# A Hyena and SGU block, MLP, convolution module and HGRN layer

A Trainium2 kernel in raw Bass, and a series of changes to it. Each change is traced through the code, then its result is given.

The kernel carries 256 tokens of width 2048 through several layers, with features on the 128 partitions and 16 tiles in XR. Python code first builds one instruction list per engine: `op` and `dma` append an entry and return a token, a semaphore with the count it will reach, and later entries wait on such tokens. Weight halves stream through a DMA ring, and the operands of the weight matmuls are split into a high and a low float32r part; for the activations of several layers `lagged` does this up to two tiles behind the producer through four shared tmpA buffers. Products land in three rotating PSUM banks guarded by `main_free`, while other banks hold filters, statistics and head scores. Generators in `ticks` and closures in `later` queue further work between the matmul blocks.

## The inputs

The reference program's inputs, by name, type and shape:

~~~text
x: float32 [1, 256, 2048]
c: float32 [1, 2048]
w_ada: float32 [1, 2048, 12288]
b_ada: float32 [1, 12288]
w_in: float32 [1, 2048, 9216]
b_in: float32 [1, 9216]
sgu_ln_g: float32 [1, 1024]
sgu_ln_b: float32 [1, 1024]
sgu_w: float32 [1, 8, 128, 128]
sgu_b: float32 [1, 8, 128]
hy_conv_w: float32 [1, 3, 3072]
hy_conv_b: float32 [1, 3072]
hy_w1: float32 [1, 33, 64]
hy_b1: float32 [1, 64]
hy_w2: float32 [1, 64, 64]
hy_b2: float32 [1, 64]
hy_freq: float32 [1, 64]
hy_w3: float32 [1, 64, 4096]
hy_skip: float32 [1, 2, 1024]
w_branch_a: float32 [1, 1024, 2048]
w_branch_b: float32 [1, 1024, 2048]
w_o: float32 [1, 2048, 2048]
b_o: float32 [1, 2048]
ln1_g: float32 [1, 2048]
ln1_b: float32 [1, 2048]
w_m1: float32 [1, 2048, 8192]
b_m1: float32 [1, 8192]
w_m2: float32 [1, 8192, 2048]
b_m2: float32 [1, 2048]
ln2_g: float32 [1, 2048]
ln2_b: float32 [1, 2048]
positions_2: int32 [1, 256]
conv_norm_2: float32 [1, 2048]
conv_w_in_2: float32 [1, 2048, 6144]
conv_dw_2: float32 [1, 31, 2048]
conv_dw_b_2: float32 [1, 2048]
conv_ln_g_2: float32 [1, 2048]
conv_ln_b_2: float32 [1, 2048]
conv_w_out_2: float32 [1, 2048, 2048]
hgrn_norm_2: float32 [1, 2048]
hgrn_w_in_2: float32 [1, 2048, 10240]
hgrn_lb_fwd_2: float32 [2, 2048]
hgrn_lb_bwd_2: float32 [2, 2048]
hgrn_o_norm_2: float32 [1, 128]
hgrn_w_out_2: float32 [1, 2048, 2048]
diff_norm_2: float32 [0, 2048]
diff_w_in_2: float32 [0, 2048, 8192]
diff_q_norm_2: float32 [0, 128]
diff_k_norm_2: float32 [0, 128]
diff_lam_q1_2: float32 [0, 128]
diff_lam_k1_2: float32 [0, 128]
diff_lam_q2_2: float32 [0, 128]
diff_lam_k2_2: float32 [0, 128]
diff_sub_norm_2: float32 [0, 256]
diff_w_out_2: float32 [0, 2048, 2048]
fnet_norm_2: float32 [0, 2048]
fnet_w_in_2: float32 [0, 2048, 4096]
fnet_group_w_2: float32 [0, 8, 256, 256]
fnet_w_out_2: float32 [0, 2048, 2048]
~~~

## The kernel

This version passes the check below. Parts that the changes do not touch are left out, as marked.

~~~python
import math
from collections import deque
from contextlib import ExitStack
import numpy as np
import concourse.bass as bass
from concourse import mybir
F32 = mybir.dt.float32
F32R = mybir.dt.float32r
U8 = mybir.dt.uint8
ACT = mybir.ActivationFunctionType
ALU = mybir.AluOpType
P = 128
T = 256
D = 2048
ALPHA = 2.0 ** 0.25
RING = 4
NSPLIT = 4
NTRIPLE = 9
NEARLY = 3
ZH, ZU, ZV, ZG = 16, 0, 8, 40
def columns():
    at, off = {}, 0
    for name, n in (("c", 16), ("b_ada", 96), ("b_in", 72), ("sgu_ln_g", 8), ("sgu_ln_b", 8),
                    ("hy_conv_w", 72), ("hy_conv_b", 24), ("hy_skip", 16), ("b_o", 16),
                    ("ln1_g", 16), ("ln1_b", 16), ("b_m1", 64), ("b_m2", 16), ("ln2_g", 16), ("ln2_b", 16),
                    ("conv_norm_2", 16), ("conv_dw_2", 31 * 16), ("conv_dw_b_2", 16), ("conv_ln_g_2", 16),
                    ("conv_ln_b_2", 16), ("hgrn_norm_2", 16), ("hgrn_lb_fwd_2", 32), ("hgrn_lb_bwd_2", 32),
                    ("hgrn_o_norm_2", 1)):
        at[name] = (off, n)
        off += n
    return at, off
COLS, NCOLS = columns()
def shape_constants():
    f = np.float32
    L = T
# ... lines 36 to 60 left out
class Program:
    def __init__(self, nc, sem):
        self.nc = nc
        self.sem = sem
        self.queue = {e: [] for e in ("PE", "ACT", "DVE", "POOL", "SP")}
        self.now = {}
        self.count = {}
        self.phase("p0")
    def phase(self, name):
        for e in ("PE", "ACT", "DVE", "POOL"):
            self.now[e] = self.sem(f"{name}_{e}")
            self.count[self.now[e].name] = 0
    def op(self, engine, fn, *waits, signal=True):
        token = None
        if signal:
            s = self.now[engine]
            self.count[s.name] += 1
            token = (s, self.count[s.name])
        self.queue[engine].append((flat(waits), fn, token and (token[0], 1)))
        return token
    def dma(self, engine, sem, out, in_, *waits):
        self.count[sem.name] = self.count.get(sem.name, 0) + 16
        token = (sem, self.count[sem.name])
        self.queue[engine].append((flat(waits), lambda e: e.dma_start(out, in_), (sem, 16)))
        return token
    def emit(self, engine, eng):
# ... lines 87 to 97 left out
def flat(waits):
    out = []
    for w in waits:
        if w is None:
            continue
        if isinstance(w, list):
            out += flat(w)
        else:
            out.append(w)
    return out
def build(nc, d, out):
    ctx = ExitStack()
    with ctx:
        _build(nc, ctx, d, out)
def _build(nc, ctx, d, out):
    def sb(name, shape, dt=F32):
        return ctx.enter_context(nc.sbuf_tensor(name, shape, dt))
    def sem(name):
        return ctx.enter_context(nc.semaphore(name))
# ... lines 117 to 121 left out
    with nc.sbuf_tensor("Ah", [P, 16, T], F32R) as Ah, nc.sbuf_tensor("Al", [P, 16, T], F32R) as Al:
        pass
    AF = sb("AF", [P, 2, 4096])
    with nc.sbuf_tensor("Bh", [P, 32, T], F32R) as Bh, nc.sbuf_tensor("Bl", [P, 32, T], F32R) as Bl:
        pass
    BF = sb("BF", [P, 64, T])
    XR = sb("XR", [P, 16, T])
# ... lines 129 to 135 left out
    ps = [ctx.enter_context(nc.psum_tensor(f"ps{i}", [P, 512], F32)) for i in range(8)]
    def col(name, i=0):
        o = COLS[name][0] + i
        return vec[:, o:o + 1]
# ... lines 140 to 146 left out
    KC = [k_tok, t_ones]
    order = []
    def stream(name, n, parts=(0, 1)):
        for part in parts:
            order.append((name, n, part))
# ... lines 152 to 183 left out
    arrived, slot_of, half_ready, half_free = {}, {}, {}, {}
    def load():
        while ring_free and st["dma"] < len(order):
            j = st["dma"]
            name, n, part = order[j]
            i, freed = ring_free.popleft()
            slot_of[j] = i
            arrived[j] = dma("SP", s_ring[i], ring[i][:], d[name][n][:, 8 * part:8 * part + 8, :], freed)
            st["dma"] += 1
    def split_upto(i):
        while st["split"] <= min(i, len(order) - 1):
            h = st["split"]
            load()
            if h not in arrived or (h >= NSPLIT and (h - NSPLIT) not in half_free):
                return
            src = ring[slot_of[h]][:]
            hi, lo = wh[h % NSPLIT], wl[h % NSPLIT]
            freed = half_free.get(h - NSPLIT)
            t1 = op("ACT", lambda e, hi=hi, src=src: e.copy(hi[:], src), arrived[h], freed)
            t2 = op("DVE", lambda e, hi=hi, lo=lo, src=src: e.tensor_tensor(lo[:], src, hi[:].bitcast(F32), ALU.subtract),
                    arrived[h], t1, freed)
            half_ready[h] = [t1, t2]
            ring_free.append((slot_of[h], [t1, t2]))
            st["split"] += 1
            load()
# ... lines 209 to 211 left out
    def run_later(part):
        if part == 0:
            todo = list(later)
            del later[:]
            for f in todo:
                f()
            for g in tasks:
                next(g, None)
        for g in list(ticks):
            if next(g, 0) == 0:
                ticks.remove(g)
    def flush():
        while later:
            todo = list(later)
            del later[:]
            for f in todo:
                f()
    def mm_block(dst, kind, rhs, first, last, *waits, halves_of=(0, 1), hold=None):
# ... lines 230 to 254 left out
        return tok
    def split_operand(hi, lo, src, *waits, low="POOL"):
        t1 = op("ACT", lambda e: e.copy(hi, src), *waits)
        t2 = op(low, lambda e: e.tensor_tensor(lo, src, hi.bitcast(F32), ALU.subtract), t1)
        return [t1, t2]
    main_free = [None, None, None]
    st["bank"] = 0
    def bank():
        st["bank"] = (st["bank"] + 1) % 3
        return st["bank"]
    tmp_free = [None] * 4
    st["tmp"] = 0
    def tmp():
        st["tmp"] = (st["tmp"] + 1) % 4
        return st["tmp"]
    def lagged(hi, lo, ready, low, *free):
        pend = []
        def high(i, x, t):
            pend[i][2] = op("ACT", lambda e: e.copy(hi(i), tmpA[x][:]), t, *free)
        def rest(i, x, t):
            ready[i] = tmp_free[x] = [t, op(low(i), lambda e: e.tensor_tensor(
                lo(i), tmpA[x][:], hi(i).bitcast(F32), ALU.subtract), t, *free)]
        def push(i, x, t):
            pend.append([i, x, t])
            if i >= 1:
                high(*pend[i - 1])
            if i >= 2:
                rest(*pend[i - 2])
            if i == 15:
                high(*pend[15])
                rest(*pend[14])
                rest(*pend[15])
        return push
    Ahi, Alo = lambda i: Ah[:, i, :], lambda i: Al[:, i, :]
    def Bop(ready, base=0):
        return lambda k: (Bh[:, base + k, :], Bl[:, base + k, :], ready[base + k])
    def Aop(ready):
        return lambda k: (Ah[:, k, :], Al[:, k, :], ready[k])
# ... lines 293 to 302 left out
    def ada_load():
        j = ada["at"]
        if j >= 192:
            return
        i = j % len(ada_slots)
        ada_here[j] = dma("SP", s_ada[i], ada_slots[i], d["w_ada"][j // 2].rearrange("p a b -> p (a b)")[
            :, 1024 * (j % 2):1024 * (j % 2) + 1024], ada_free[i])
        ada["at"] += 1
    def ada_add(acc):
        j = ada["n"]
        w = ada_slots[j % len(ada_slots)]
        k = j % 16
        if k == 0:
            t = op("DVE", lambda e: e.tensor_scalar(acc, w, cnd[:, 0:1], None, ALU.mult), ada_here[j],
                   t_cond, ada["read"].get(id(acc)))
        else:
            t = op("DVE", lambda e: e.scalar_tensor_tensor(acc, w, cnd[:, k:k + 1], acc, ALU.mult, ALU.add),
                   ada_here[j], ada["last"][id(acc)])
        ada["last"][id(acc)] = ada_free[j % len(ada_slots)] = t
        ada["n"] += 1
        if k == 15:
            g = j // 16
            def reduce():
                bk = bank()
                for c in range(8):
                    tp = op("PE", lambda e, c=c: e.matmul(ps[bk][:, c:c + 1], acc[:, c * P:c * P + P], ones[:, 0, 0:1],
                                                          start=True, stop=True), t, main_free[bk], KC, signal=c == 7)
                ada["read"][id(acc)] = tp
                o = COLS["b_ada"][0] + 8 * g
                main_free[bk] = ada["mod"] = op("DVE", lambda e: e.tensor_tensor(
                    mod[:, 8 * g:8 * g + 8], ps[bk][:, 0:8], vec[:, o:o + 8], ALU.add), tp, KC)
            later.append(reduce)
    def ada_next(acc, upto):
        if ada["n"] < upto:
            ada_load()
            ada_add(acc)
# ... lines 339 to 352 left out
    def filter_loads(names):
        for name in names:
            dst = {"k_dft": dft, "k_feats": feats, "hy_w1": w1, "hy_w2": w2, "hy_b": hb, "hy_w3": w3,
                   "k_window": win}[name]
            fw[name] = dma("SP", s_f[name], dst, d[name], t_cond if name == "k_dft" else None)
    kscr = nc.dram_tensor("kscr", [2, 4, P, 1024], F32, kind="Internal").ap()
    TWO_PI = 2.0 * math.pi
# ... lines 360 to 362 left out
    MAGIC = 12582912.0
    def sine_layer(dst, pre, bcol, *waits):
        t = op("DVE", lambda e: e.tensor_scalar(ha, pre, hb[:, bcol:bcol + 1], hb[:, 2:3], ALU.add, ALU.mult), *waits)
        rel = t
        t = op("DVE", lambda e: e.tensor_scalar(hn, ha, 1.0 / TWO_PI, MAGIC, ALU.mult, ALU.add), t)
        t = op("DVE", lambda e: e.tensor_scalar(hn, hn, MAGIC, None, ALU.subtract), t)
        for c in (C1, C2, C3):
            t = op("DVE", lambda e, c=c: e.scalar_tensor_tensor(ha, hn, -c, ha, ALU.mult, ALU.add), t)
        t = op("DVE", lambda e: e.tensor_scalar(ha, ha, 3.1415925, -3.1415925, ALU.min, ALU.max), t)
        return op("ACT", lambda e: e.activation(dst, ha, ACT.Sin), t), rel
    def filters():
# ... lines 374 to 388 left out
        def windowed():
            t, tt, n, b, u = pend.pop(0)
            free[u] = op("DVE", lambda e: e.tensor_tensor(
                hw[:, tt, n * 512:n * 512 + 512], ps[b][:], win[:, tt, (n % 2) * 512:(n % 2) * 512 + 512],
                ALU.mult), t, fw["k_window"])
            done.append(free[u])
        for tt in range(2):
            for n in range(8):
                b = 3 + i % 3
                t = op("PE", lambda e, tt=tt, n=n, b=b: e.matmul(ps[b][:], h2[:, tt * P:tt * P + P],
                                                                 w3[:, n * 512:n * 512 + 512], start=True, stop=True),
                       t2, free[i % 3], fw["hy_w3"])
                if pend:
                    windowed()
                pend.append((t, tt, n, b, i % 3))
                i += 1
                yield
        windowed()
        yield
        hsd = [[], []]
        over = []
        tms = [win[:, 0, 0:512], win[:, 0, 512:1024], win[:, 1, 0:512], win[:, 1, 512:1024]]
        for c in range(4):
            for tt in range(2):
                f = hw[:, tt, c * 512:c * 512 + 512]
                g = hw[:, tt, 2048 + c * 512:2048 + c * 512 + 512]
                tm = tms[(2 * c + tt) % 4]
                ta = op("DVE", lambda e, f=f, g=g, tm=tm: e.tensor_tensor(tm, f, g, ALU.subtract), done[-1],
                        over[-4:-3])
                tb = op("POOL", lambda e, f=f, g=g: e.tensor_tensor(f, f, g, ALU.add), ta)
                tc = op("ACT", lambda e, g=g, tm=tm: e.copy(g, tm), tb)
                hsd[c // 2] += [tb, tc]
                over.append(tc)
            yield
        ksb = BFf[:, 0:2048].rearrange("p (u x) -> p u x", u=2)
        kfree = [None, None]
        free = [list(free)] * 3
        i = 0
        for o in range(2):
            for q in range(4):
                u = (4 * o + q) % 2
                parts = []
                for ri in range(2):
                    b = 3 + i % 3
                    for m in range(2):
                        for tt in range(2):
                            src = hw[:, tt, ri * 2048 + o * 1024 + q * 256:ri * 2048 + o * 1024 + q * 256 + 256]
                            t = op("PE", lambda e, b=b, m=m, tt=tt, ri=ri, src=src: e.matmul(
                                ps[b][:, m * 256:m * 256 + 256], dft[:, 2 * ri + tt, m * P:m * P + P], src,
                                start=tt == 0, stop=tt == 1), [hsd[o], free[i % 3], fw["k_dft"]] if m + tt == 0 else [],
                                signal=(m + tt == 2))
                    free[i % 3] = op("ACT", lambda e, b=b, u=u, ri=ri: e.copy(
                        ksb[:, u, ri * 512:ri * 512 + 512], ps[b][:]), t, kfree[u], done[-1])
                    parts.append(free[i % 3])
                    i += 1
                    yield
                kfree[u] = dma("POOL", s_scr[u], kscr[o, q], ksb[:, u, :], parts)
        filters.done = [kfree[0], kfree[1], free]
        filters.stored = kfree[1]
    accs = [AF[:, 0, 1024 * i:1024 * i + 1024] for i in range(2)]
    s_x = sem("s_x")
    filter_loads(("k_feats", "hy_w1", "hy_w2", "hy_b"))
    fg = None
    for j in range(7):
        ada_load()
    for j in range(64):
        if ada["at"] < 64:
            ada_load()
        if j == 1:
            filter_loads(("hy_w3",))
        if j == 3:
            filter_loads(("k_window",))
        if j == 12:
            filter_loads(("k_dft",))
            t_mask = dma("SP", sem("s_mask"), maskf, d["k_masks"])
        if j == 30:
            t_mask = op("DVE", lambda e: e.tensor_copy(masks[:], maskf), t_mask)
        if j == 40:
            t_x = dma("SP", s_x, XR[:].rearrange("p a b -> p (a b)"), d["x"])
        ada_add(accs[(j // 16) % 2])
        if j == 1:
            fg = filters()
        if fg:
            next(fg, None)
        if j == 52:
            load()
        if j == 58:
            split_upto(NSPLIT - 1)
        if j % 16 == 3:
            flush()
    flush()
    for _ in fg:
        pass
    ada_slots[:], ada_free[:], s_ada[:] = ada_slots[6:], ada_free[6:], s_ada[6:]
    t_mod1 = op("DVE", lambda e: e.tensor_scalar(mod[:, 16:32], mod[:, 16:32], 1.0, None, ALU.add), ada["mod"])
    acc1 = XR[:, 4:8, :].rearrange("p a b -> p (a b)")
    acc2 = misc[:, 2048:3072]
    pr.phase("p1")
    split_upto(NSPLIT - 1)
    ada_load()
    h_ready = {}
    push = lagged(Ahi, Alo, h_ready, lambda i: "POOL" if i % 3 == 1 else "DVE")
    for k in range(16):
        i = tmp()
        if k % 4 == 3:
            t = op("ACT", lambda e, k=k, i=i: e.activation(tmpA[i][:], XR[:, k, :], ACT.Identity, bias=mod[:, k:k + 1],
                                                           scale=mod[:, 16 + k:17 + k]), t_x, t_mod1, tmp_free[i])
        else:
            t = op("DVE", lambda e, k=k, i=i: e.tensor_scalar(tmpA[i][:], XR[:, k, :], mod[:, 16 + k:17 + k],
                                                              mod[:, k:k + 1], ALU.mult, ALU.add), t_x, t_mod1,
                   tmp_free[i])
        push(k, i, t)
    zh = lambda i: BF[:, i, :]
    uu = lambda i: BF[:, 24 + i, :]
    vv = lambda i: BF[:, 32 + i, :]
    gate = lambda i: BF[:, 40 + i, :] if i < 24 else XR[:, i - 16, :]
    pad = [misc[:, 2048 + 260 * i:2048 + 260 * i + 258] for i in range(2)]
    padz = [op("DVE", lambda e, i=i, c=c: e.memset(pad[i][:, c:c + 1], 0.0), t_mask) for i in range(2) for c in (0, 257)]
    pad_free = [None, None]
    zh_ready, u_ready, v_ready, g_ready = {}, {}, {}, {}
    BI = lambda n: col("b_in", n)
    filt_free = filters.done
    def conv_chain(i, src, taps, dst, bias_ap, *waits):
        w = [col("hy_conv_w", 24 * j + i) for j in range(3)]
        t = op("DVE", lambda e: e.tensor_scalar(dst, src[:, 0:256], w[0], bias_ap, ALU.mult, ALU.add), *waits)
        for j in (1, 2):
            t = op("DVE", lambda e, j=j: e.scalar_tensor_tensor(dst, src[:, j:j + 256], w[j], dst, ALU.mult, ALU.add), t)
        return t
    ut = misc[:, 2600:3112].rearrange("p (a c) -> p a c", a=2)
# ... lines 518 to 522 left out
    t_h_all = [h_ready[i] for i in range(16)]
    def hyena():
        k_free = t_h_all
        ut_free = yr_free = None
# ... lines 527 to 580 left out
    def ln_mean(i, n, row, tile, bankap, ready, free, out):
        out["mean"] = op("PE", lambda e: e.matmul(bankap, ones[:, row, :], tile, start=i == 0, stop=i == n - 1),
                         ready, KC, free)
    sm = sb("sm", [P, 16])
    t_eps = [op("DVE", lambda e, j=j, v=v: e.memset(sm[:, j:j + 1], v)) for j, v in enumerate((1e-5, 1e-6))]
    def square_sums(bk, i, n, row, sq, *waits):
        return op("PE", lambda e: e.matmul(ps[bk][:, 0:256], ones[:, row, :], sq, start=i == 0, stop=i == n - 1), *waits)
    def rsqrt_rows(bk, scale, eps, dst, *waits):
        eps = sm[:, 0:1] if eps == 1e-5 else sm[:, 1:2]
        t = op("ACT", lambda e: e.activation(dst, ps[bk][:, 0:256], ACT.Sqrt, scale=scale, bias=eps), t_eps, *waits)
        yield
        rsqrt_rows.done = op("DVE", lambda e: e.reciprocal(dst, dst), t)
    def layer_norm(group, tiles, n, gs, row, eps, sq, stat, mean, vb, t_mean, ready, var_free, after):
        sqf = [None, None]
        subs = []
        for g in range(n // gs):
            ap = group(g)
            sa = sq[g % 2]
            bc = mean.unsqueeze(1).to_broadcast([P, gs, T])
            ts = op("DVE", lambda e, ap=ap, bc=bc: e.tensor_tensor(ap, ap, bc, ALU.subtract), t_mean,
                    [ready[i] for i in range(g * gs, g * gs + gs)])
            subs.append(ts)
            tq = op("ACT", lambda e, ap=ap, sa=sa: e.activation(sa.rearrange("p (a b) -> p a b", a=gs), ap, ACT.Square),
                    ts, sqf[g % 2])
            for i in range(gs):
                t = square_sums(vb, g * gs + i, n, row, sa[:, i * T:i * T + T], tq, var_free)
            sqf[g % 2] = t
            if (g * gs) % 4 == 0:
                yield
        layer_norm.mean_free = subs[-1]
        yield from rsqrt_rows(vb, 1.0, eps, stat, t, subs)
        layer_norm.var_free = t = rsqrt_rows.done
        for i in range(n):
            t2 = op("DVE", lambda e, i=i: e.tensor_tensor(tiles(i), tiles(i), stat, ALU.mult), t, subs[i // gs], sqf)
            after(i, t2)
            if i % 4 == 3:
                yield
        layer_norm.stat_free = t2
# ... lines 619 to 624 left out
    vstat = {}
    def sgu():
        vn = {}
        def after(i, t):
            vn[i] = op("DVE", lambda e: e.tensor_scalar(vv(i), vv(i), col("sgu_ln_g", i), col("sgu_ln_b", i),
                                                        ALU.mult, ALU.add), t)
# ... lines 631 to 717 left out
    for n in range(16):
        bk = bank()
        ya, yb = ps[bk][:, 0:256], ps[bk][:, 256:512]
        mm_block(ya, "w_ab", Aop(ab), True, True, main_free[bk], halves_of=(0,))
        t = mm_block(yb, "w_ab", Aop(ab), True, True, halves_of=(1,))
        x, y = tmp(), tmp()
        t1 = op("DVE", lambda e, x=x, ya=ya, n=n: e.tensor_tensor(tmpA[x][:], ya, gate(n), ALU.mult), t, g_ready[n],
                tmp_free[x])
        t2 = op("DVE", lambda e, y=y, yb=yb, n=n: e.tensor_tensor(tmpA[y][:], yb, gate(16 + n), ALU.mult),
                g_ready[16 + n], tmp_free[y])
        main_free[bk] = t2
        t3 = op("DVE", lambda e, x=x, y=y: e.tensor_tensor(tmpA[x][:], tmpA[x][:], tmpA[y][:], ALU.add), t1, t2)
        tmp_free[y] = t3
        m_ready[n] = tmp_free[x] = split_operand(Bh[:, n, :], Bl[:, n, :], tmpA[x][:], t3, ab_all)
        ada_next(acc1 if ada["n"] < 144 else acc2, 160)
    flush()
    t_x = dma("POOL", sem("s_x2"), XR[:].rearrange("p a b -> p (a b)"), d["x"], t2, sgu.done, hyena.bfree[7],
              ada["read"][id(acc1)])
    xr_ready = {}
    def residual(kind, rhs, n, blocks, scale, bias, alpha, *waits):
        bk = bank()
        dst = ps[bk][:, 0:256]
        for i in range(blocks):
            t = mm_block(dst, kind, rhs[i], i == 0, i == blocks - 1, main_free[bk])
        x = tmp()
        if bias is None:
            t = op("ACT", lambda e: e.activation(tmpA[x][:], dst, ACT.Identity, scale=scale), t, tmp_free[x], list(waits[1:]))
        else:
            t = op("ACT", lambda e: e.activation(tmpA[x][:], dst, ACT.Identity, scale=scale, bias=bias), t,
                   tmp_free[x], list(waits[1:]))
        main_free[bk] = t
        t = op("DVE", lambda e: e.scalar_tensor_tensor(XR[:, n, :], XR[:, n, :], alpha, tmpA[x][:], ALU.mult, ALU.add),
               t, waits[0])
        tmp_free[x] = xr_ready[n] = t
    lnst = {}
    mean_ap = ps[7][:, 0:256]
# ... lines 754 to 756 left out
    rstd = statb[:, 0:256]
    def mean_later(n, free, tile=xt, ready=xr_ready):
        later.append(lambda: ln_mean(n, 16, 2, tile(n), mean_ap, ready[n], free, lnst))
    for n in range(16):
# ... lines 761 to 771 left out
    def after1(i, t):
        x = tmp()
        if i % 2:
            t1 = op("DVE", lambda e: e.tensor_scalar(tmpA[x][:], XR[:, i, :], gp[:, i:i + 1], gp[:, 16 + i:17 + i],
                                                     ALU.mult, ALU.add), t, t_gp, tmp_free[x])
        else:
            t1 = op("ACT", lambda e: e.activation(tmpA[x][:], XR[:, i, :], ACT.Identity, scale=gp[:, i:i + 1],
                                                  bias=gp[:, 16 + i:17 + i]), t, t_gp, tmp_free[x])
        xr_ready[i] = t1
        push1(i, x, t1)
# ... lines 782 to 784 left out
    def late_gain():
        for i in range(16):
            xr_ready[i] = op("POOL", lambda e, i=i: e.tensor_scalar(XR[:, i, :], XR[:, i, :], col("ln1_g", i),
                                                                    col("ln1_b", i), ALU.mult, ALU.add), xr_ready[i])
            yield
# ... lines 790 to 819 left out
    flush()
    def square(i, ready, free):
        k = i % 2
        tq = op("ACT", lambda e: e.activation(lsq[0][:, k * T:k * T + T], XR[:, i, :], ACT.Square), ready,
                square.free[k])
        square.free[k] = lnst["mean"] = square_sums(7, i, 16, 2, lsq[0][:, k * T:k * T + T], tq, free)
    square.free = [None, None]
    def rms(gain, ready, a_free):
        for _ in rsqrt_rows(7, 1.0, 1e-6, rstd, lnst["mean"], layer_norm.stat_free):
            pass
        t = rms.bank_free = rsqrt_rows.done
        made = {}
        push = lagged(Ahi, Alo, made, lambda i: "POOL" if i % 3 == 1 else "DVE", a_free)
        for i in range(16):
            x = tmp()
            t2 = op("DVE", lambda e, i=i, x=x: e.scalar_tensor_tensor(tmpA[x][:], XR[:, i, :], col(gain, i),
                                                                    rstd, ALU.mult, ALU.mult), t,
                    tmp_free[x], ready[i])
            push(i, x, t2)
        return made
    def after2(i, t):
        xr_ready[i] = op("ACT", lambda e: e.activation(XR[:, i, :], XR[:, i, :], ACT.Identity, scale=col("ln2_g", i),
                                                       bias=col("ln2_b", i)), t)
        square(i, xr_ready[i], layer_norm.mean_free)
    for _ in layer_norm(xg, xt, 16, 4, 2, 1e-5, lsq, rstd, mean_ap, 6, lnst["mean"], xr_ready,
                        layer_norm.var_free, after2):
        pass
    pr.phase("p6")
    a_ready = rms("conv_norm_2", xr_ready, b_free)
    cpad = [misc[:, 2048 + 288 * i:2048 + 288 * i + 286] for i in range(2)]
    cacc = [misc[:, 2624 + 256 * i:2880 + 256 * i] for i in range(2)]
    pacc = [misc[:, 3136 + 256 * i:3392 + 256 * i] for i in range(2)]
    NTMP = 6
    ptmp = [misc[:, 3648 + 256 * i:3904 + 256 * i] for i in range(NTMP)]
    pt_free = [None] * NTMP
    st["pt"] = 0
    NPOOL = 14
    cz = [op("DVE", lambda e, i=i, c=c: e.memset(cpad[i][:, c:c + 15], 0.0), xr_ready[15]) for i in range(2)
          for c in (0, 271)]
    cz += [rms.bank_free]
    cp_free = [None, None]
    y_ready, sz_ready = {}, {}
    def taps(n, tv):
        cp, ca, pa, o = cpad[n % 2], cacc[n % 2], pacc[n % 2], BF[:, n, :]
        tap = lambda j: col("conv_dw_2", 16 * j + n)
        free = cp_free[n % 2]
        nd = 31 - NPOOL
# ... lines 867 to 869 left out
        for step in range(steps):
# ... lines 871 to 880 left out
            for j in range(nd * step // steps, nd * (step + 1) // steps):
                if j == 0:
                    acc[0] = op("DVE", lambda e: e.tensor_scalar(o, cp[:, 0:256], tap(0), col("conv_dw_b_2", n),
                                                                 ALU.mult, ALU.add), tv, b_free)
                elif j == 1:
                    acc[1] = op("DVE", lambda e: e.tensor_scalar(ca, cp[:, 1:257], tap(1), None, ALU.mult), tv, free)
                else:
                    a = ca if j % 2 else o
                    acc[j % 2] = op("DVE", lambda e, a=a, j=j: e.scalar_tensor_tensor(
                        a, cp[:, j:j + 256], tap(j), a, ALU.mult, ALU.add), acc[j % 2])
            if step == steps - 1:
                ta = op("DVE", lambda e: e.tensor_tensor(o, o, ca, ALU.add), acc[0], acc[1])
                y_ready[n] = cp_free[n % 2] = op("POOL", lambda e: e.tensor_tensor(o, o, pa, ALU.add), ta, tp)
            yield
        yield
        yield
        ln_mean(n, 16, 2, o, mean_ap, y_ready[n], rms.bank_free, lnst)
    c_ready = {}
    def conv_norm():
        for _ in range(4):
            yield
        yield from layer_norm(lambda g: BF[:, 4 * g:4 * g + 4, :], lambda i: BF[:, i, :], 16, 4, 2, 1e-6, lsq,
                              rstd, mean_ap, 6, lnst["mean"], y_ready, layer_norm.var_free,
                              c_ready.__setitem__)
    for n in n_cv:
        bk = bank()
        dst = ps[bk][:, 0:256]
        t = mm_block(dst, "conv_w_in_2", Aop(a_ready), True, True, main_free[bk])
        if 16 <= n < 32:
            xb = tmp()
            t_sig = op("ACT", lambda e, xb=xb, dst=dst: e.activation(tmpA[xb][:], dst, ACT.Sigmoid), t, tmp_free[xb])
            main_free[bk] = t_sig
        elif n < 16:
            t = op("DVE", lambda e, cp=cpad[n % 2], dst=dst, xb=xb: e.tensor_tensor(cp[:, 15:271], dst, tmpA[xb][:],
                                                                                  ALU.mult),
                   t, t_sig, cp_free[n % 2], cz)
            main_free[bk] = tmp_free[xb] = t
            ticks.append(taps(n, t))
        else:
            xs = tmp()
            t = op("ACT", lambda e, xs=xs, dst=dst: e.activation(tmpA[xs][:], dst, ACT.Sigmoid), t, tmp_free[xs])
            main_free[bk] = tmp_free[xs] = sz_ready[n - 32] = op("DVE", lambda e, n=n, xs=xs, dst=dst: e.tensor_tensor(
                BF[:, n - 16, :], tmpA[xs][:], dst, ALU.mult), t, b_free)
            if n == 32 + NTRIPLE + 1:
                ticks.append(conv_norm())
    for g in ticks:
        for _ in g:
            pass
    del ticks[:]
    t_cv_done = st["done"]
    y_norm = c_ready
    c_ready = {}
    push = lagged(lambda i: Bl[:, i, :], lambda i: Bl[:, 16 + i, :], c_ready, lambda i: "POOL" if i % 3 == 1 else "DVE",
                  b_free)
    made = {}
    for i in range(18):
        if i < 16:
            x = tmp()
            made[i] = x, op("ACT", lambda e, i=i, x=x: e.activation(
                tmpA[x][:], BF[:, i, :], ACT.Silu, scale=col("conv_ln_g_2", i), bias=col("conv_ln_b_2", i)), y_norm[i],
                tmp_free[x])
        if 1 <= i <= 16:
            x, t = made[i - 1]
            t = op("DVE", lambda e, i=i - 1, x=x: e.tensor_tensor(tmpA[x][:], tmpA[x][:], BF[:, 16 + i, :], ALU.mult), t,
                   sz_ready[i - 1])
            push(i - 1, x, t)
    def add_to_x(n, dst, t):
        return op("DVE", lambda e: e.tensor_tensor(XR[:, n, :], XR[:, n, :], dst, ALU.add), t, xr_ready[n])
    def add_residual(kind, rhs, n):
        bk = bank()
        dst = ps[bk][:, 0:256]
        t = mm_block(dst, kind, rhs, True, True, main_free[bk])
        main_free[bk] = xr_ready[n] = add_to_x(n, dst, t)
    a_ready = {}
    push8 = lagged(Ahi, Alo, a_ready, lambda i: "DVE", t_cv_done)
    def next_operand(n):
        square(n, xr_ready[n], [layer_norm.mean_free, layer_norm.var_free])
        x = tmp()
        push8(n, x, op("ACT", lambda e: e.activation(tmpA[x][:], XR[:, n, :], ACT.Copy, scale=col("hgrn_norm_2", n)),
                       xr_ready[n], tmp_free[x]))
    for n in range(16):
        add_residual("conv_w_out_2", lambda k: (Bl[:, k, :], Bl[:, 16 + k, :], c_ready[k]), n)
        later.append(lambda n=n: next_operand(n))
    flush()
# ... lines 965 to 982 left out
    t_e0 = [op("DVE", lambda e, u=u, k=k: e.memset(ecum[u][k][:, 0:1], 0.0), t_co_done) for u in range(2)
            for k in range(2)]
    szb = [misc[:, 3400:3656], misc[:, 3656:3912], misc[:, 0:256]]
    osq = [misc[:, 4000 + 256 * u:4256 + 256 * u] for u in range(2)]
    ost = [misc[:, 4600 + 256 * u:4856 + 256 * u] for u in range(2)]
    oraw = [misc[:, 5120 + 256 * u:5376 + 256 * u] for u in range(2)]
    vraw = misc[:, 256:512]
    vraw_free = [t_rms]
    sig = [misc[:, 1024:1536], misc[:, 1536:2048]]
    slot = lambda u, i, n=1: BF[:, (16 if u == 0 else 48) + i:(16 if u == 0 else 48) + i + n, :].rearrange(
        "p a b -> p (a b)")
    z_free = [t_rms] * 3
    free = {(n, u): t_co_done for n in ("k", "q", "e", "E", "o") for u in range(2)}
    sig_free = t_co_done
    bank_last = {b: t_rms for b in (3, 4, 5, 6, 7)}
    o_ready = {}
    halvings = (128, 64, 32, 16, 8, 4, 2, 1, 0)
    def head(hd, r):
        u = hd % 2
        q = slot(u, 0)
        kk = [slot(u, 1), slot(u, 2)]
        E = [slot(u, 6, 2), slot(u, 8, 2)]
        Kp = [slot(u, 10 + i) for i in range(3)]
        Qp = [slot(u, 13 + i) for i in range(3)]
        A = slot(u, 4, 2).rearrange("p (a s t) -> p a s t", a=2, s=2)
        V = slot(u, 3)
        e_free = [None, free["E", u]]
        kq_free = [free["q", u]] * 3
        diff, made, score, done = {}, {}, {}, []
        split = lambda ap, h: ap.rearrange("p (n s h) -> p n s h", s=2, h=h)
        def differences(li):
            h, v = halvings[li], li % 2
            nb = T // (2 * h)
            Ev = E[v].rearrange("p (k n s h) -> p k n s h", k=2, s=2, h=h)
# ... lines 1017 to 1025 left out
            diff[li] = free["e", u] = ts
        def scaled(li):
            h, w, v = halvings[li], li % 3, li % 2
            if not h:
                t = op("POOL", lambda e: e.tensor_tensor(Kp[w], kk[0], kk[1], ALU.add), r["k0"], r["k1"], kq_free[w])
                made[li] = Kp[w], q, [r["q"], t]
                free["k", u] = [t, made[li - 1][2]]
                return
            Ev = E[v].rearrange("p (k n s h) -> p k n s h", k=2, s=2, h=h)
            t = op("ACT", lambda e: e.activation(E[v], E[v], ACT.Exp), diff[li])
            tq = []
            for dst, src, k, s in ((Kp[w], kk[0], 0, 0), (Kp[w], kk[1], 1, 1), (Qp[w], q, 1, 0), (Qp[w], q, 0, 1)):
                tq.append(op("POOL", lambda e, dst=split(dst, h), src=split(src, h), k=k, s=s: e.tensor_tensor(
                    dst[:, :, s, :], src[:, :, s, :], Ev[:, k, :, s, :], ALU.mult), t, r["q"], r["k0"], r["k1"],
                    kq_free[w]))
            e_free[v] = free["E", u] = tq
            made[li] = Kp[w], Qp[w], tq
        def scores(li):
            h, b = halvings[li], 4 + li % 3
            Ku, Qu, tq = made[li]
            for s in range(2):
                x = 1 - s if h == 128 else s
                t = op("PE", lambda e, s=s, x=x, Ku=Ku, Qu=Qu: e.matmul(
                    ps[b][:, s * P:s * P + P], Ku[:, s * P:s * P + P], Qu[:, x * P:x * P + P], start=True, stop=True),
                    tq, bank_last[b])
            score[li] = kq_free[li % 3] = free["q", u] = t
        def place(li):
            h, b = halvings[li], 4 + li % 3
            if h == 128:
                t = op("ACT", lambda e: e.copy(slot(u, 5), ps[b][:, 0:256]), score[li], free["o", u])
            else:
                mk = masks[:, li - 1, :].unsqueeze(1).to_broadcast([P, 2, P])
                pv = ps[b][:, 0:256].rearrange("p (s t) -> p s t", s=2)
                t = op("DVE", lambda e: e.copy_predicated(A[:, 0, :, :], mk, pv), score[li], t_mask, done)
            done.append(t)
            bank_last[b] = t
        t_ln = op("ACT", lambda e: e.activation(E[0], E[0], ACT.Ln), r["f"])
        yield
        for k in range(2):
            r[f"e{k}"] = e_free[0] = op("DVE", lambda e, k=k: e.tensor_tensor_scan(
                ecum[u][k][:, 1:257], one_row, slot(u, 6 + k), 0.0, ALU.mult, ALU.add), t_ln, t_one, t_e0,
                free["e", u])
        LAG = 4
# ... lines 1069 to 1081 left out
                scaled(step - 1)
            if step < 8:
                differences(step)
            yield
        for tt in range(2):
            for s in range(2):
                t = op("PE", lambda e, tt=tt, s=s: e.matmul(
                    ps[3][:, tt * P:tt * P + P], V[:, s * P:s * P + P],
                    A[:, 0 if s == tt else 1, s, :], start=s == 0, stop=s == 1), r["v"], done, bank_last[3])
        free["o", u] = t
        yield
        t_sq = op("ACT", lambda e: e.activation(osq[u], ps[3][:, 0:256], ACT.Square), t)
        t_o = bank_last[3] = op("ACT", lambda e: e.copy(oraw[u], ps[3][:, 0:256]), t)
        yield
        t = square_sums(7, 0, 1, 0, osq[u], t_sq, bank_last[7])
        yield
        yield from rsqrt_rows(7, 1.0 / 128, 1e-6, ost[u], t)
        bank_last[7] = t = rsqrt_rows.done
        t = op("DVE", lambda e: e.scalar_tensor_tensor(oraw[u], oraw[u], col("hgrn_o_norm_2"), ost[u], ALU.mult,
                                                       ALU.mult), t, t_o)
        t = z_free[hd % 3] = op("DVE", lambda e: e.tensor_tensor(oraw[u], oraw[u], szb[hd % 3], ALU.mult), t, r["z"])
        yield
        o_ready[hd] = split_operand(Bh[:, hd, :], Bl[:, hd, :], oraw[u], t, t_co_done)
        free["w", u] = o_ready[hd]
    for hd in range(16):
        u = hd % 2
        r = {}
        for part in (1, 2, 4, 0, 3):
            if part == 2:
                dst = ps[bk][:, 256:512]
            else:
                bk = bank()
                dst = ps[bk][:, 0:256]
            t = mm_block(dst, "hgrn_w_in_2", Aop(a_ready), True, True, main_free[bk])
            if part in (1, 2):
                both, bkk = ps[bk][:], bk
            elif part == 4:
                ta = op("DVE", lambda e, both=both: e.tensor_tensor(
                    sig[0].rearrange("p (a b) -> p a b", a=2), both.rearrange("p (a b) -> p a b", a=2),
                    rstd.unsqueeze(1).to_broadcast([P, 2, T]), ALU.mult), t, t_rms, sig_free)
                main_free[bkk] = ta
                zb = szb[hd % 3]
                tz = main_free[bk] = op("DVE", lambda e, dst=dst, zb=zb: e.tensor_tensor(zb, dst, rstd, ALU.mult), t,
                                        t_rms, z_free[hd % 3])
                t1 = op("ACT", lambda e: e.activation(sig[1], sig[0], ACT.Sigmoid, scale=-1.0), ta, sig_free)
                t0 = op("ACT", lambda e: e.activation(sig[0], sig[0], ACT.Sigmoid), ta, t1)
                x = tmp()
                t2 = op("ACT", lambda e, x=x, zb=zb: e.activation(tmpA[x][:], zb, ACT.Sigmoid), tz, tmp_free[x])
                r["f"] = []
                for k in range(2):
                    lb = lbt[:, 32 * k + hd:32 * k + hd + 1]
                    om = lbt[:, 32 * k + 16 + hd:32 * k + 17 + hd]
                    w = sig[0][:, 256 * k:256 * k + 256]
                    t = op("DVE", lambda e, w=w, lb=lb, om=om: e.tensor_scalar(w, w, om, lb, ALU.mult, ALU.add), t0, t_lb)
                    r["f"].append(op("DVE", lambda e, w=w, u=u, k=k: e.tensor_scalar(
                        slot(u, 6 + k), w, 2.0 ** -64, None, ALU.max), t, free["E", u]))
                for k in range(2):
                    om = lbt[:, 32 * k + 16 + hd:32 * k + 17 + hd]
                    sig_free = r[f"k{k}"] = op("DVE", lambda e, u=u, k=k, om=om: e.tensor_scalar(
                        slot(u, 1 + k), sig[1][:, 256 * k:256 * k + 256], om, None, ALU.mult), t1, free["k", u], t_lb)
                r["z"] = tmp_free[x] = op("POOL", lambda e, x=x, zb=zb: e.tensor_tensor(zb, tmpA[x][:], zb, ALU.mult),
                                          t2, tz)
                ticks.append(head(hd, r))
            else:
                n = "q" if part == 0 else "i"
                r[n] = main_free[bk] = op("DVE", lambda e, o=slot(u, 0) if n == "q" else vraw, dst=dst: e.tensor_tensor(
                    o, dst, rstd, ALU.mult), t, t_rms, free["q", u] if n == "q" else vraw_free[0])
    s_out = sem("s_out")
    outs = []
    held = []
    for n, part in n_out:
        if n < NEARLY:
            dst = ps[n][:, 0:256]
            mm_block(dst, "hgrn_w_out_2", Bop(o_ready), part == 0, part == 1, main_free[n], halves_of=(part,),
                     hold=held if part else None)
            if (n, part) == (NEARLY - 1, 1):
# ... lines 1158 to 1171 left out
    def _(eng):
        pr.emit("SP", eng)
    @block.gpsimd
    def _(eng):
        pr.emit("POOL", eng)
    @block.scalar
    def _(eng):
        pr.emit("ACT", eng)
    @block.vector
    def _(eng):
        pr.emit("DVE", eng)
    @block.tensor
    def _(eng):
        pr.emit("PE", eng)
_BLOCKS = ("w_in", "w_o", "w_m1", "w_m2", "conv_w_in_2", "conv_w_out_2", "hgrn_w_in_2", "hgrn_w_out_2")
def _blocks(w):
    k, n = w.shape
    return np.ascontiguousarray(w.reshape(k // D, 16, P, n // P, P).transpose(3, 0, 2, 1, 4)).reshape(-1, P, 16, P)
# ... lines 1190 to 1208 left out
def kernel(**inputs):
# ... lines 1210 to 1213 left out
    d = {n: nc.dram_tensor("in_" + n, v.shape, mybir.dt.from_np(v.dtype), kind="ExternalInput").ap()
         for n, v in arrays.items()}
    out = nc.dram_tensor("out_0", (P, 16, T), F32, kind="ExternalOutput").ap()
# ... lines 1217 to 1221 left out
~~~

## The check

Each version is built for the chip and then run in the instruction-level simulator with its race detector on. The run must end, and the outputs must be finite and agree with the reference within bounds. A version can fail by a data race (a PSUM bank conflict among them), a semaphore race, a deadlock, NaN or inf, wrong values, a read of memory that it has not written, or a refusal by the build. The simulator fills memory that was never written with NaN and refuses most reads of bytes that still belong to an earlier tile.

## Change 1, to the kernel above

~~~diff
--- before.py
+++ after.py
@@ -406,7 +406,6 @@
         windowed()
         yield
         hsd = [[], []]
-        over = []
         tms = [win[:, 0, 0:512], win[:, 0, 512:1024], win[:, 1, 0:512], win[:, 1, 512:1024]]
         for c in range(4):
             for tt in range(2):
@@ -414,11 +413,10 @@
                 g = hw[:, tt, 2048 + c * 512:2048 + c * 512 + 512]
                 tm = tms[(2 * c + tt) % 4]
                 ta = op("DVE", lambda e, f=f, g=g, tm=tm: e.tensor_tensor(tm, f, g, ALU.subtract), done[-1],
-                        over[-4:-3])
+                        hsd[0])
                 tb = op("POOL", lambda e, f=f, g=g: e.tensor_tensor(f, f, g, ALU.add), ta)
                 tc = op("ACT", lambda e, g=g, tm=tm: e.copy(g, tm), tb)
                 hsd[c // 2] += [tb, tc]
-                over.append(tc)
             yield
         ksb = BFf[:, 0:2048].rearrange("p (u x) -> p u x", u=2)
         kfree = [None, None]
~~~

The change drops the list over and makes each subtraction into tm wait on hsd[0], as it stands when that subtraction is queued, instead of on the copy four steps back. Two things are to be checked: whether the tokens in hsd[0] include the last read of each tm buffer before it is rewritten, and whether every token waited on comes from an operation that can finish before that subtraction.

The loop runs steps s = 2c + tt from 0 to 7 with `tms[(2 * c + tt) % 4]`, so steps 4 to 7 rewrite the buffers of steps 0 to 3. Each buffer's last reader is the ACT copy `tc`. `hsd[c // 2] += [tb, tc]` puts steps 0 to 3 into `hsd[0]`, which holds 0, 2, 4 and 6 tokens at those steps and 8 during steps 4 to 7. `op` copies the list through `flat(waits)` when it queues, so step s from 4 on waits on all eight, the copy of step s - 4 among them. Steps 0 to 3 write over `win`; `done[-1]`, the last windowed product, carries a DVE count that includes all earlier ones.

`hsd[0]` is extended after `ta` is queued, so step s sees tokens of earlier steps only. Step 1 waits on `tc` of step 0, which waits on its `tb`, which waits on its `ta`. A token exists only once its operation is queued; following waits and queue predecessors therefore always leads to earlier entries and closes no circle. The added waits cost overlap in steps 1 to 4 and leave every value alone.

Verdict: it passes the check.

Result: the version passed the check.

## Change 2, to the kernel above

~~~diff
--- before.py
+++ after.py
@@ -1088,7 +1088,7 @@
                 t = op("PE", lambda e, tt=tt, s=s: e.matmul(
                     ps[3][:, tt * P:tt * P + P], V[:, s * P:s * P + P],
                     A[:, 0 if s == tt else 1, s, :], start=s == 0, stop=s == 1), r["v"], done, bank_last[3])
-        free["o", u] = t
+        free["o", u] = free["i", u] = t
         yield
         t_sq = op("ACT", lambda e: e.activation(osq[u], ps[3][:, 0:256], ACT.Square), t)
         t_o = bank_last[3] = op("ACT", lambda e: e.copy(oraw[u], ps[3][:, 0:256]), t)
@@ -1116,17 +1116,11 @@
             if part in (1, 2):
                 both, bkk = ps[bk][:], bk
             elif part == 4:
-                ta = op("DVE", lambda e, both=both: e.tensor_tensor(
-                    sig[0].rearrange("p (a b) -> p a b", a=2), both.rearrange("p (a b) -> p a b", a=2),
-                    rstd.unsqueeze(1).to_broadcast([P, 2, T]), ALU.mult), t, t_rms, sig_free)
-                main_free[bkk] = ta
-                zb = szb[hd % 3]
-                tz = main_free[bk] = op("DVE", lambda e, dst=dst, zb=zb: e.tensor_tensor(zb, dst, rstd, ALU.mult), t,
-                                        t_rms, z_free[hd % 3])
-                t1 = op("ACT", lambda e: e.activation(sig[1], sig[0], ACT.Sigmoid, scale=-1.0), ta, sig_free)
-                t0 = op("ACT", lambda e: e.activation(sig[0], sig[0], ACT.Sigmoid), ta, t1)
+                t0 = op("ACT", lambda e, both=both: e.activation(sig[0], both, ACT.Sigmoid), t, sig_free)
+                t1 = op("ACT", lambda e, both=both: e.activation(sig[1], both, ACT.Sigmoid, scale=-1.0), sig_free)
+                main_free[bkk] = t1
                 x = tmp()
-                t2 = op("ACT", lambda e, x=x, zb=zb: e.activation(tmpA[x][:], zb, ACT.Sigmoid), tz, tmp_free[x])
+                t2 = op("ACT", lambda e, x=x, dst=dst: e.activation(tmpA[x][:], dst, ACT.Sigmoid), tmp_free[x])
                 r["f"] = []
                 for k in range(2):
                     lb = lbt[:, 32 * k + hd:32 * k + hd + 1]
@@ -1139,8 +1133,8 @@
                     om = lbt[:, 32 * k + 16 + hd:32 * k + 17 + hd]
                     sig_free = r[f"k{k}"] = op("DVE", lambda e, u=u, k=k, om=om: e.tensor_scalar(
                         slot(u, 1 + k), sig[1][:, 256 * k:256 * k + 256], om, None, ALU.mult), t1, free["k", u], t_lb)
-                r["z"] = tmp_free[x] = op("POOL", lambda e, x=x, zb=zb: e.tensor_tensor(zb, tmpA[x][:], zb, ALU.mult),
-                                          t2, tz)
+                r["z"] = tmp_free[x] = main_free[bk] = op("DVE", lambda e, x=x, dst=dst, hd=hd: e.tensor_tensor(
+                    szb[hd % 3], tmpA[x][:], dst, ALU.mult), t2, z_free[hd % 3])
                 ticks.append(head(hd, r))
             else:
                 n = "q" if part == 0 else "i"
~~~

The change feeds the Sigmoid activations and the z product directly from PSUM, drops their rstd multiplications, moves the z product to DVE, and records free["i", u]. Two things are to be checked: whether t1 and t2, which carry no matmul token, read their banks only after the matmuls have finished, and whether the forget gates and szb receive the values the reference defines without rstd.

`t0` waits on `t`, the token of part 4's matmuls, and `t1` and `t2` stand behind it in the ACT queue. The Trainium skill's page "PSUM — Partial Sum Buffer" calls that queue strict FIFO and says matmuls complete in program order, so `t` also covers parts 1 and 2. Both later activations read finished banks, and the DVE product follows through `t2`. `main_free` names the last reader of each bank, so this place holds.

The operand of `hgrn_w_in_2` is built in `next_operand` with `ACT.Copy, scale=col("hgrn_norm_2", n)`: XR times the gain, without the token's 1/rms. That factor varies only along T, so it may be applied after the matmul, and `o, dst, rstd, ALU.mult` still does so for q and i. The gates now take Sigmoid of the raw product `both`, and no later scaling undoes a factor missing inside a Sigmoid.

`szb` becomes Sigmoid(`dst`) times `dst`, again unnormalised. It multiplies `oraw` after the `ost` normalisation, so its excess scale goes straight into `o_ready`. The forget gates, the keys and z all differ from the reference, and the output is wrong.

Verdict: it gives wrong values.

Result: the version gave wrong values.

~~~text
output 0 (1, 256, 2048): relative error 9.303e+00 (under 2e-2 is asked for); farthest at (0, 87, 1673): -6011.7333984375 for -488.72418212890625
~~~

## Change 3, to the kernel above

~~~diff
--- before.py
+++ after.py
@@ -446,7 +446,7 @@
         filters.done = [kfree[0], kfree[1], free]
         filters.stored = kfree[1]
     accs = [AF[:, 0, 1024 * i:1024 * i + 1024] for i in range(2)]
-    s_x = sem("s_x")
+    s_x = [sem(f"s_x{i}") for i in range(4)]
     filter_loads(("k_feats", "hy_w1", "hy_w2", "hy_b"))
     fg = None
     for j in range(7):
@@ -463,17 +463,15 @@
             t_mask = dma("SP", sem("s_mask"), maskf, d["k_masks"])
         if j == 30:
             t_mask = op("DVE", lambda e: e.tensor_copy(masks[:], maskf), t_mask)
-        if j == 40:
-            t_x = dma("SP", s_x, XR[:].rearrange("p a b -> p (a b)"), d["x"])
+        if j == 57:
+            t_x = [dma("SP", s_x[i], XR[:, 4 * i:4 * i + 4, :].rearrange("p a b -> p (a b)"),
+                       d["x"][:, 1024 * i:1024 * i + 1024]) for i in range(4)]
+            load()
         ada_add(accs[(j // 16) % 2])
         if j == 1:
             fg = filters()
         if fg:
             next(fg, None)
-        if j == 52:
-            load()
-        if j == 58:
-            split_upto(NSPLIT - 1)
         if j % 16 == 3:
             flush()
     flush()
@@ -484,7 +482,6 @@
     acc1 = XR[:, 4:8, :].rearrange("p a b -> p (a b)")
     acc2 = misc[:, 2048:3072]
     pr.phase("p1")
-    split_upto(NSPLIT - 1)
     ada_load()
     h_ready = {}
     push = lagged(Ahi, Alo, h_ready, lambda i: "POOL" if i % 3 == 1 else "DVE")
@@ -492,12 +489,14 @@
         i = tmp()
         if k % 4 == 3:
             t = op("ACT", lambda e, k=k, i=i: e.activation(tmpA[i][:], XR[:, k, :], ACT.Identity, bias=mod[:, k:k + 1],
-                                                           scale=mod[:, 16 + k:17 + k]), t_x, t_mod1, tmp_free[i])
+                                                           scale=mod[:, 16 + k:17 + k]), t_x[k // 4], t_mod1, tmp_free[i])
         else:
             t = op("DVE", lambda e, k=k, i=i: e.tensor_scalar(tmpA[i][:], XR[:, k, :], mod[:, 16 + k:17 + k],
-                                                              mod[:, k:k + 1], ALU.mult, ALU.add), t_x, t_mod1,
+                                                              mod[:, k:k + 1], ALU.mult, ALU.add), t_x[k // 4], t_mod1,
                    tmp_free[i])
         push(k, i, t)
+        if k in (3, 6):
+            split_upto(0 if k == 3 else 1)
     zh = lambda i: BF[:, i, :]
     uu = lambda i: BF[:, 24 + i, :]
     vv = lambda i: BF[:, 32 + i, :]
@@ -731,7 +730,7 @@
         m_ready[n] = tmp_free[x] = split_operand(Bh[:, n, :], Bl[:, n, :], tmpA[x][:], t3, ab_all)
         ada_next(acc1 if ada["n"] < 144 else acc2, 160)
     flush()
-    t_x = dma("POOL", sem("s_x2"), XR[:].rearrange("p a b -> p (a b)"), d["x"], t2, sgu.done, hyena.bfree[7],
+    t_x = dma("POOL", sem("s_xagain"), XR[:].rearrange("p a b -> p (a b)"), d["x"], t2, sgu.done, hyena.bfree[7],
               ada["read"][id(acc1)])
     xr_ready = {}
     def residual(kind, rhs, n, blocks, scale, bias, alpha, *waits):
@@ -928,22 +927,6 @@
             pass
     del ticks[:]
     t_cv_done = st["done"]
-    y_norm = c_ready
-    c_ready = {}
-    push = lagged(lambda i: Bl[:, i, :], lambda i: Bl[:, 16 + i, :], c_ready, lambda i: "POOL" if i % 3 == 1 else "DVE",
-                  b_free)
-    made = {}
-    for i in range(18):
-        if i < 16:
-            x = tmp()
-            made[i] = x, op("ACT", lambda e, i=i, x=x: e.activation(
-                tmpA[x][:], BF[:, i, :], ACT.Silu, scale=col("conv_ln_g_2", i), bias=col("conv_ln_b_2", i)), y_norm[i],
-                tmp_free[x])
-        if 1 <= i <= 16:
-            x, t = made[i - 1]
-            t = op("DVE", lambda e, i=i - 1, x=x: e.tensor_tensor(tmpA[x][:], tmpA[x][:], BF[:, 16 + i, :], ALU.mult), t,
-                   sz_ready[i - 1])
-            push(i - 1, x, t)
     def add_to_x(n, dst, t):
         return op("DVE", lambda e: e.tensor_tensor(XR[:, n, :], XR[:, n, :], dst, ALU.add), t, xr_ready[n])
     def add_residual(kind, rhs, n):
~~~

The change loads XR in four DMAs with separate semaphores, moves the first weight splits into the h loop, and removes the Silu and gating loop after conv_norm. Two things are to be checked: whether each quarter of XR is written only when its bytes are free and read only after its own s_x token, and whether Bl and c_ready hold the gated operand that conv_w_out_2 multiplies.

Each of the four DMAs writes 1024 columns, tiles 4i to 4i + 3, from the matching columns of `d["x"]`. Together they cover the 4096 columns of the single DMA in the version it starts from, also without a wait, and stand later in the SP queue (j = 57 against 40). Tile k waits on `t_x[k // 4]`, whose count is the full 16 of its own semaphore; the Trainium skill's page "DMA: Bandwidth & Descriptors" takes that as all data landed. The reads are ordered.

`conv_norm` passes `c_ready.__setitem__` to `layer_norm`, so `c_ready[i]` is the token of the in-place product by `stat` in `BF[:, i, :]`. The removed loop applied Silu with `conv_ln_g_2` and `conv_ln_b_2`, multiplied by `BF[:, 16 + i, :]` and pushed the two parts into `Bl[:, i, :]` and `Bl[:, 16 + i, :]`.

`add_residual("conv_w_out_2", ...)` still multiplies `Bl[:, k, :]` and `Bl[:, 16 + k, :]`. All 16 keys of `c_ready` exist and their waits are met, so the matmuls run, but on bytes that earlier phases left in Bl. `add_to_x` adds those products to XR, and the output is wrong.

Verdict: it gives wrong values.

Result: the version gave wrong values.

~~~text
output 0 (1, 256, 2048): relative error 1.416e+00 (under 2e-2 is asked for); farthest at (0, 202, 1034): -429.4707946777344 for 342.1588439941406
~~~
